# A change to a kernel

A Trainium2 kernel in Tile. Each change is traced through the code before it is run; then its result is given, and at the end why.

## The inputs

From the reference program:

~~~python
D_MODEL = 1024
BATCH = 1
SEQ = 512
DEPTH = 1
F32 = jnp.float32
CHUNK = 64
N_BRANCH = 4
BRANCH_WIDTH = D_MODEL
EPS = 1e-6
SSM_HEAD_DIM = 64
SSM_HEADS = BRANCH_WIDTH // SSM_HEAD_DIM
SSM_GROUPS = 4
SSM_STATE = 128
SSM_CONV = 4
SSM_XBC = BRANCH_WIDTH + 2 * SSM_GROUPS * SSM_STATE
LRU_BLOCKS = 16
LRU_BLOCK = BRANCH_WIDTH // LRU_BLOCKS
LRU_CONV = 4
LRU_C = 8.0
RET_HEADS = 8
RET_QK_DIM = 64
RET_V_DIM = BRANCH_WIDTH // RET_HEADS
RET_QK = RET_HEADS * RET_QK_DIM
ROPE_BASE = 10000.0
RWKV_HEAD = 64
RWKV_HEADS = BRANCH_WIDTH // RWKV_HEAD
RWKV_W_LORA = 64
RWKV_A_LORA = 64
RWKV_G_LORA = 128
RWKV_IN = 3 * BRANCH_WIDTH + RWKV_W_LORA + RWKV_A_LORA + RWKV_G_LORA
RWKV_LN_EPS = 64e-5
D_FF = 256 * ((8 * D_MODEL // 3 + 255) // 256)
FFN_CONV = 3
IN_SPLITS = (BRANCH_WIDTH, SSM_XBC, SSM_HEADS,
             BRANCH_WIDTH, BRANCH_WIDTH,
             RET_QK, RET_QK, BRANCH_WIDTH, BRANCH_WIDTH,
             RWKV_IN,
             N_BRANCH * D_MODEL)
def setup_inputs(seed=0):
    out = dict(first_inputs(seed))
    for name, value in second_inputs(seed + 1).items():
        if name != "x":
            out[name + "_2"] = value
    return out
def setup_inputs(seed=0):
    import zlib
    import numpy as np
    out = dict(_drawn_inputs(seed))
    spreads = {}
    factors = {'mix_norm_2': 8.0,
     'w_in_2': 5.684,
     'a_cmp_pos_k_2': 8.0,
     'a_cmp_w1_k_2': 8.0,
     'a_cmp_w2_k_2': 8.0,
     'a_cmp_pos_v_2': 8.0,
     'a_cmp_w1_v_2': 8.0,
     'a_cmp_w2_v_2': 8.0,
     'b_sinks_2': 64.0,
     'c_q_norm_2': 8.0,
     'c_w_q_up_2': 8.0,
     'c_kv_norm_2': 8.0,
     'c_w_kv_up_2': 8.0,
     'w_branch_gate_2': 8.0,
     'w_branch_a_2': 7.421,
     'w_branch_b_2': 8.0,
     'w_branch_c_2': 8.0,
     'w_out_2': 5.061,
     'ffn_norm_2': 52.82,
     'ple_norm_2': 64.0,
     'w_ple_gate_2': 39.464,
     'p_2': 8.0,
     'w_ple_proj_2': 8.0}
    for name, (base, spread) in spreads.items():
        noise = np.random.default_rng([zlib.crc32(name.encode()), seed]).standard_normal(out[name].shape)
        drawn = base * np.exp(spread * noise) if base else spread * noise
        out[name] = __import__('jax').numpy.asarray(drawn.astype(out[name].dtype))
    for name, factor in factors.items():
        out[name] = (out[name] * factor).astype(out[name].dtype)
    return out
~~~

## The kernel

This version passes the check below. Parts that the changes do not touch are left out, as marked.

~~~python
import itertools
import math
from contextlib import ExitStack
import concourse.bass as bass
import concourse.tile as tile
from concourse import mybir
from concourse.masks import make_identity
from concourse._compat import with_exitstack
F32 = mybir.dt.float32
F32R = mybir.dt.float32r
I32 = mybir.dt.int32
AF = mybir.ActivationFunctionType
ALU = mybir.AluOpType
AX = mybir.AxisListType
PSUM = bass.MemoryType.PSUM
DRAM = bass.MemoryType.DRAM
P = 128
S = 512
D = 1024
KC = D // P
EPS = 1e-6
FF1 = 2816
NFF = FF1 // P
# ... lines 24 to 29 stand in the diff
GC = math.sqrt(2.0 / math.pi)
def _param_layout():
    sizes = [
        ("norm_mix", 8), ("ssm_conv_w", 64), ("ssm_conv_b", 16), ("ssm_norm", 8), ("ssm_d", 8),
        ("lru_conv_w", 32), ("lru_conv_b", 8), ("lru_b_a", 8), ("lru_b_i", 8), ("lru_lam", 8),
        ("ret_norm", 8), ("rwkv_mu", 26), ("rwkv_w0", 8), ("rwkv_a0", 8), ("rwkv_k_k", 8),
        ("rwkv_k_a", 8), ("rwkv_r_k", 8), ("rwkv_ln_w", 8), ("rwkv_ln_b", 8), ("norm_ffn", 8),
        ("ffn_conv_w", 132), ("ffn_conv_b", 44), ("norm_final", 8),
        ("mix_norm_2", 16), ("ffn_norm_2", 16), ("ple_norm_2", 16), ("c_q_norm_2", 4),
# ... lines 39 to 59 left out
class Unit:
    def __init__(self, b, pool, T, n, sc, keys, mask, mw, v, out, gate=None, sink=None, add=False, done=None):
        self.__dict__.update(locals())
    def scores(self):
        b, n = self.b, self.n
        pt = b.psum()
        for lo, hi, prods in self.keys:
            for i, (q, k) in enumerate(prods):
# ... lines 68 to 70 left out
    def softmax(self):
# ... lines 72 to 74 left out
        mx, sm = b.t2("a2", T), b.t2("a2", T)
        nc.vector.tensor_reduce(mx, s, axis=AX.X, op=ALU.max)
        if self.sink is None:
            b.ts(mx, mx, -self.sc)
        else:
            b.ts(mx, mx, self.sc)
            b.tt(mx, mx, self.sink, ALU.max)
            es = b.t2("a2", T)
# ... lines 83 to 85 left out
        self.P = b.pt_(self.pool, "P")
# ... lines 87 to 89 left out
        if self.sink is not None:
            b.add(sm, sm, es)
        nc.vector.reciprocal(sm, sm)
        if self.gate is not None:
            b.mul(sm, sm, self.gate)
        self.coef = sm
    def transposes(self):
        b, w = self.b, self.T * self.n
        pt = b.psum()
# ... lines 99 to 101 left out
        b.act(self.PT[:, :w], pt[:, :w], AF.Copy)
    def values(self):
        b, T = self.b, self.T
        po = b.plt()
        nb = self.n // P
        for t in range(T):
            for k in range(nb):
                b.mm(po[:, 64 * t:64 * t + 64], self.PT[:, (t * nb + k) * P:(t * nb + k + 1) * P], self.v[t][k],
                     start=k == 0, stop=k == nb - 1)
        if self.add:
            for t in range(T):
                b.stt(self.out, po[:, 64 * t:64 * t + 64], self.coef[:, t:t + 1], self.out, ALU.mult, ALU.add)
        else:
            b.mul(self.out.rearrange("p (t d) -> p t d", t=T), po[:, :64 * T].rearrange("p (t d) -> p t d", t=T),
                  self.coef[:, :, None].to_broadcast([P, T, 64]))
        if self.done is not None:
            self.done()
class B:
    def __init__(self, ctx, tc, ap):
# ... lines 121 to 123 left out
        self.wr = e(tc.tile_pool(name="wr", bufs=NWR))
        self.wh = e(tc.tile_pool(name="wh", bufs=3))
        self.tiny = e(tc.tile_pool(name="tiny", bufs=4))
        self.hp = e(tc.tile_pool(name="hp", bufs=1, reuse_waits="tile"))
        self.pj = e(tc.tile_pool(name="pj", bufs=2, space=PSUM))
        self.ps = e(tc.tile_pool(name="ps", bufs=4, space=PSUM))
        self.pl = e(tc.tile_pool(name="pl", bufs=2, space=PSUM))
        self.dr = e(tc.tile_pool(name="dr", bufs=1, space=DRAM))
        self.n = 0
    def name(self, s):
        self.n += 1
        return f"{s}{self.n}"
    def act(self, out, in_, f, bias=0.0, scale=1.0, accum=None):
        if accum is None:
            return self.nc.scalar.activation(out, in_, f, bias=bias, scale=scale)
        return self.nc.scalar.activation(out, in_, f, bias=bias, scale=scale, accum_out=accum)
    def dma(self, out, in_):
        return self.nc.sync.dma_start(out, in_)
    def mm(self, out, lhsT, rhs, start=True, stop=True):
        return self.nc.tensor.matmul(out, lhsT, rhs, start=start, stop=stop)
    def tt(self, out, a, b, op):
        return self.nc.vector.tensor_tensor(out, a, b, op=op)
    def mul(self, out, a, b):
        return self.tt(out, a, b, ALU.mult)
    def add(self, out, a, b):
        return self.tt(out, a, b, ALU.add)
# ... lines 150 to 155 left out
    def stt(self, out, a, s, b, op0=ALU.mult, op1=ALU.mult):
        return self.nc.vector.scalar_tensor_tensor(out, a, s, b, op0=op0, op1=op1)
# ... lines 158 to 160 left out
    def psum(self):
        return self.ps.tile([P, S], F32, tag="ps", name=self.name("ps"))
    def pjt(self):
        return self.pj.tile([P, S], F32, tag="pj", name=self.name("pj"))
    def plt(self):
        return self.pl.tile([P, S], F32, tag="pl", name=self.name("pl"))
    def split(self, hi, lo, src, scale=None):
# ... lines 168 to 174 left out
        raw = self.wr.tile([P, 1024], F32, tag="wr", name=self.name("wr"))
        self.dma(raw[:, :n], src)
        hi = self.wh.tile([P, 1024], F32R, tag="whi", name=self.name("whi"))
        lo = self.wh.tile([P, 1024], F32R, tag="wlo", name=self.name("wlo"), bufs=2)
# ... lines 179 to 181 left out
        (wh, wl), (xh, xl) = ws, xs
        self.mm(out, wh, xh, start=first, stop=False)
        self.mm(out, wh, xl, start=False, stop=False)
        self.mm(out, wl, xh, start=False, stop=last)
    def pmm(self, w, off, x, kc, m=P):
        (hi, lo), (xh, xl) = w, x
        pt = self.pjt()
# ... lines 189 to 192 left out
    def proj(self, src, x, kc=KC, m=P):
        return self.pmm(self.wtile(src, kc * m), 0, x, kc, m)
# ... lines 195 to 199 left out
    def rstd_rows(self, sq, dst, n=D):
        pt = self.psum()
# ... lines 202 to 210 left out
        pr = self.psum()
# ... lines 212 to 217 left out
        self.act(e, ax, AF.Exp, scale=-1.0)
# ... lines 219 to 268 left out
    def first_norm(self):
        self.new_h()
        with self.tc.tile_pool(name="n1", bufs=1, reuse_waits="tile") as pool:
# ... lines 272 to 288 left out
    def rwkv_setup(self, pool):
        nc = self.nc
        self.rk = {}
# ... lines 292 to 295 left out
        self.PC = self.cp1.tile([P, 8, 8], F32, name="PC")
        self.NPC = self.cp1.tile([P, 8, 8], F32, name="NPC")
# ... lines 298 to 317 left out
        self.act(t, ps, AF.Copy, scale=self.dpar["mu1"][:, ch:ch + 1])
# ... lines 319 to 325 left out
        self.act(self.sg, t, AF.Tanh, scale=0.5)
# ... lines 327 to 333 left out
    def rwkv_core(self, pool, p):
# ... lines 335 to 339 left out
        rk = self.rk
# ... lines 341 to 343 left out
        self.act(u, psw, AF.Tanh, bias=self.dpar["w0h"][:, p:p + 1], scale=0.5)
# ... lines 345 to 348 left out
        self.act(Pt, cum, AF.Exp, scale=-CDEC)
        self.act(cum, cum, AF.Exp, scale=CDEC)
# ... lines 351 to 355 left out
        self.act(a, psa, AF.Tanh, bias=self.dpar["a0h"][:, p:p + 1], scale=0.5)
# ... lines 357 to 359 left out
        self.act(sq, k, AF.Square, scale=self.par("rwkv_k_k", p))
# ... lines 361 to 369 left out
        KR = pool.tile([P, 8, 2, 64], F32, tag="KR", name=self.name("KR"), bufs=2)
# ... lines 371 to 375 left out
        self.act(a, a, AF.Identity, scale=self.par("rwkv_k_a", p), bias=self.dpar["ka1"][:, p:p + 1])
# ... lines 377 to 390 left out
        BO = pool.tile([P, 8, 2, 64], F32, tag="BO", name=self.name("BO"))
        KV = pool.tile([P, 8, 64], F32, tag="KV", name=self.name("KV"))
        AR = pool.tile([P, 8, 2, 64], F32, tag="AR", name=self.name("AR"))
        yield
        for hf in range(2):
            bd = self.bd[hf]
            h4 = slice(4 * hf, 4 * hf + 4)
            for src, n in ((kk, "b"), (k, "k")):
                for h in range(2):
                    q = slice(64 * h, 64 * h + 64)
                    self.mul(bd[n][q, :, q], c3(src)[q, h4], c3(cum)[q, h4])
            ps1, ps2 = self.psum(), self.psum()
            for i in range(4):
                nc.tensor.transpose(ps1[:, i * P:(i + 1) * P], bd["b"][:, i], self.ident)
            bN = pool.tile([P, 4, P], F32, tag="bN", name=self.name("bN"), bufs=2)
            self.act(bN.rearrange("p c t -> p (c t)"), ps1, AF.Copy)
            self.dma(rk["bN"][p][:, h4], bN)
# ... lines 408 to 410 left out
            self.act(kN.rearrange("p c t -> p (c t)"), ps2, AF.Copy)
            g1, g2 = self.psum(), self.psum()
            for i in range(4):
                self.mm(g1[:, i * P:(i + 1) * P], bd["b"][:, i],
                        KR[:, 4 * hf + i].rearrange("p a t -> p (a t)"))
            m = self.con["maskb"].rearrange("p (a t) -> p a t", a=2)
            g4 = lambda t: t.rearrange("p (c a t) -> p c a t", c=4, a=2)
            self.mul(AR[:, h4], g4(g1), m[:, None].to_broadcast([P, 4, 2, 64]))
            for i in range(4):
                self.mm(g2[:, i * P:(i + 1) * P], bd["k"][:, i],
                        KR[:, 4 * hf + i].rearrange("p a t -> p (a t)"))
            m = self.con["maskk"].rearrange("p (a t) -> p a t", a=2)
            for h in range(2):
                q = slice(64 * h, 64 * h + 64)
                self.mul(bd["br"][q, :, :, q], g4(g2)[q], m[q, None].to_broadcast([64, 4, 2, 64]))
            yield
            bo, kv = self.psum(), self.psum()
            for i in range(4):
                c = 4 * hf + i
# ... lines 430 to 433 left out
            self.act(BO[:, h4].rearrange("p c a t -> p (c a t)"), bo, AF.Copy)
            self.mul(KV[:, h4], kv[:, :256].rearrange("p (c t) -> p c t", c=4),
                     self.PC[:, p, h4, None].to_broadcast([P, 4, 64]))
            yield
        self.dma(rk["AR"][p], AR)
        for h in range(2):
            q = slice(64 * h, 64 * h + 64)
            self.dma(rk["A"][(2 * p + h) * 8:(2 * p + h) * 8 + 8].rearrange("c s t -> s c t"), AR[q, :, 0, :])
        self.dma(rk["BO"][p], BO)
        self.dma(rk["KV"][p], KV)
        yield
    def rwkv_inverse(self, pool):
        nc = self.nc
        T, Ad = self.rk["T"], self.rk["A"]
# ... lines 448 to 450 left out
        half = lambda b: slice(32 * b, 32 * b + 32)
# ... lines 452 to 478 left out
        q = lambda e: slice(32 * e, 32 * e + 32)
# ... lines 480 to 484 left out
        for k in range(4):
# ... lines 486 to 490 left out
            pw = self.psum()
# ... lines 492 to 494 left out
                nc.vector.tensor_copy(bw[q(e), :, q(e)], pw[q(e), :256].rearrange("p (g t) -> p g t", g=8))
            yield
            px = self.psum()
            for g in range(8):
                self.mm(px[:, 32 * g:32 * g + 32], bw[:, g], xr[:, 1, 8 * k + g])
            self.act(o[:, 8 * k:8 * k + 8].rearrange("p g t -> p (g t)"), px[:, :256], AF.Copy, scale=-1.0)
        for e in range(4):
            self.dma(rows(T[:, :32, 32:], e), o[q(e)])
# ... lines 503 to 565 stand in the diff
        mean = t8("om")
        nc.vector.tensor_reduce(mean, o, axis=AX.X, op=ALU.add)
        self.ts(mean, mean, 1.0 / 64)
        self.sub(o, o, mean[:, :, None].to_broadcast([P, 8, 64]))
        sq = pool.tile([P, 8, 64], F32, tag="osq", name=self.name("osq"))
        self.act(sq, o, AF.Square)
        ss = t8("oss")
        nc.vector.tensor_reduce(ss, sq, axis=AX.X, op=ALU.add)
# ... lines 574 to 580 stand in the diff
                self.mm(pt[q, c * 64:(c + 1) * 64], o[q, c], self.ident[q, q])
        t = pool.tile([P, S], F32, tag="ot", name=self.name("ot"))
        self.act(t, pt, AF.Identity, scale=self.par("rwkv_ln_w", p), bias=self.par("rwkv_ln_b", p))
# ... lines 584 to 590 stand in the diff
    def conv4(self, pool, ps, w, n, ch, b, tag, bufs=2, taps=4):
        t = pool.tile([P, S], F32, tag=tag, name=self.name(tag), bufs=bufs)
        col = lambda j: w[:, j * n + ch:j * n + ch + 1]
        self.act(t, ps, AF.Identity, scale=col(taps - 1), bias=b)
        for j in range(1, taps):
            self.stt(t[:, j:], ps[:, :S - j], col(taps - 1 - j), t[:, j:], ALU.mult, ALU.add)
        return t
    def lru(self, pool, c, y):
        nc = self.nc
        e = lambda tag, bufs=1: pool.tile([P, S], F32, tag=tag, name=self.name(tag), bufs=bufs)
        ps = self.proj(self.w1(26 + 2 * c + 1), self.h)
# ... lines 602 to 606 left out
        pr, pi = self.psum(), self.psum()
        self.mm(pr, wg[:, 0], xc)
        self.mm(pi, wg[:, 1], xc)
        w = e("lw")
        self.act(w, pr, AF.Tanh, bias=self.dpar["bah"][:, c:c + 1], scale=0.5)
        sp = self.dpar["sp4"][:, c:c + 1]
        self.act(w, w, AF.Identity, scale=sp, bias=sp)
        ti = e("lti")
        self.act(ti, pi, AF.Tanh, bias=self.dpar["bih"][:, c:c + 1], scale=0.5)
        self.stt(xc, ti, 1.0, xc, ALU.add, ALU.mult)
        a = e("la")
        self.act(a, w, AF.Exp, scale=-1.0)
        self.act(w, w, AF.Tanh)
        self.act(ti, a, AF.Square)
        self.stt(w, ti, 1.0, w, ALU.add, ALU.mult)
        self.act(w, w, AF.Sqrt, scale=0.25)
        self.mul(xc, xc, w)
        hs = e("lh")
        nc.vector.tensor_tensor_scan(hs, a, xc, 0.0, op0=ALU.mult, op1=ALU.add)
        yield
        pg = self.proj(self.w1(26 + 2 * c), self.h)
        g = e("lg")
        self.act(g, pg, AF.Square, scale=math.sqrt(0.044715))
        self.stt(g, g, 1.0, pg, ALU.add, ALU.mult)
        self.act(g, g, AF.Tanh, scale=GC)
        self.stt(g, g, 1.0, pg, ALU.add, ALU.mult)
        yo = e("ly", 2)
        self.stt(yo, hs, 0.5, g)
        self.dma(y[c], yo)
        yield
    def silu_gate(self, pool, ps, tag, tmp, bufs=1):
        z = pool.tile([P, S], F32, tag=tmp[0], name=self.name(tag), bufs=tmp[1])
        self.act(z, ps, AF.Copy, scale=0.5)
        t = pool.tile([P, S], F32, tag=tag, name=self.name(tag), bufs=bufs)
        self.act(t, z, AF.Tanh)
        self.stt(t, t, 1.0, z, ALU.add, ALU.mult)
        return t
    def ssm_setup(self, pool, tmp):
        nc, dr = self.nc, self.dr
        pt = self.proj(self.ap["w_dt"], self.h, m=16)
# ... lines 647 to 654 left out
        pn = self.psum()
        for b in range(4):
            nc.tensor.transpose(pn[:, b * 16:(b + 1) * 16], raw[:, b * P:(b + 1) * P], self.ident[:16, :16])
        x, ax, q1, q2, q3 = (t64("dt%d" % i) for i in range(5))
        nc.vector.tensor_copy(x, pn[:, :64])
# ... lines 660 to 665 left out
        pd = self.psum()
# ... lines 667 to 669 left out
        self.act(dA, pd[:16], AF.Copy, scale=sv[:, 3:4])
# ... lines 671 to 673 left out
        nc.vector.tensor_tensor_scan(cum, self.con["scanm"][:16], dA, 0.0, op0=ALU.mult, op1=ALU.add)
# ... lines 675 to 694 left out
        for src, dst in ((mid, self.midN), (de, self.deN)):
            pq = self.psum()
# ... lines 697 to 700 left out
        dec = pool.tile([16, 4], F32, name="sdec")
        self.add(dec, tot[:, :, 0], tot[:, :, 1])
# ... lines 703 to 710 left out
    def ssm_conv(self, pool, i, ch, tag, bufs):
        ps = self.proj(self.w1(i), self.h)
        t = self.conv4(pool, ps, self.dpar["scw"], 16, ch, self.dpar["scb"][:, ch:ch + 1], "scv", 2)
        th = pool.tile([P, S], F32, tag="stmp", name=self.name("sth"), bufs=2)
# ... lines 715 to 718 left out
    def ssm_group(self, pool, g, y):
        nc = self.nc
        base = 42 + 6 * g
        blk = lambda b: slice(b * P, (b + 1) * P)
# ... lines 723 to 728 left out
        bN = pool.tile([P, 4, P], F32, tag="sBN", name=self.name("sBN"))
# ... lines 730 to 741 left out
        for j in range(2):
            px = self.psum()
            for b in range(4):
                nc.tensor.transpose(px[:, blk(b)], xs[j][:, blk(b)], self.ident)
# ... lines 746 to 751 left out
        for b in range(3):
            pst = self.psum()
            self.mm(pst[:, :256], bN[:, b], xde[:, b].rearrange("p h e -> p (h e)"))
# ... lines 755 to 761 left out
        for j in range(2):
            ch = 2 * g + j
            py = self.plt()
            for e in range(2):
# ... lines 766 to 768 left out
                for b in range(4):
                    self.ts(row[:, blk(b)], row[:, blk(b)], self.midN[:, b, h:h + 1], 0.0, ALU.subtract, ALU.min)
                self.act(row, row, AF.Exp)
                self.mul(row, row, cb.rearrange("p b l -> p (b l)"))
                for b in range(4):
                    self.mm(py[64 * e:64 * e + 64, blk(b)], xdt[:, b, 2 * j + e], row[:, blk(b)])
            po = self.psum()
            for b in range(1, 4):
                self.mm(po[:, blk(b)], hp[:, b - 1, 2 * j:2 * j + 2].rearrange("p h e -> p (h e)"), cT[:, blk(b)])
# ... lines 778 to 781 left out
            self.stt(yt, xs[j], self.par("ssm_d", ch), py, ALU.mult, ALU.add)
            self.mul(er[:, P:], er[:, P:], po[:, P:])
            self.add(yt[:, P:], yt[:, P:], er[:, P:])
            z = self.silu_gate(pool, self.proj(self.w1(base + 4 + j), self.h), "sz", ("stmp", 2))
# ... lines 786 to 794 left out
    def rope(self, pool, ps, cos, sin, half, rows, tag, bufs=1, tmp=(("ropr", 1), ("rops", 1))):
        raw = pool.tile([P, S], F32, tag=tmp[0][0], name=self.name("rr"), bufs=tmp[0][1])
        self.act(raw[:rows], ps[:rows], AF.Copy)
# ... lines 798 to 808 left out
    def stack(self, pool, src, e, tag, bufs=1):
        t = pool.tile([P, S], F32R, tag=tag, name=self.name(tag), bufs=bufs)
        q, o = slice(64 * e, 64 * e + 64), slice(64 - 64 * e, 128 - 64 * e)
        self.act(t[q], src[q], AF.Copy)
        self.tt(t[o], src[q], t[q].bitcast(F32), ALU.subtract)
        return t
    def dup(self, pool, src, e, tag, bufs=1):
        th = pool.tile([P, S], F32R, tag=tag + "h", name=self.name(tag), bufs=bufs)
        tl = pool.tile([P, S], F32R, tag=tag + "l", name=self.name(tag), bufs=bufs)
        q, o = slice(64 * e, 64 * e + 64), slice(64 - 64 * e, 128 - 64 * e)
        self.act(th[q], src[q], AF.Copy)
        self.act(th[o], src[q], AF.Copy)
        self.tt(tl[q], src[q], th[q].bitcast(F32), ALU.subtract)
        self.tt(tl[o], src[q], th[q].bitcast(F32), ALU.subtract)
        return th, tl
    def ret_pair(self, pool, j, y):
        nc = self.nc
        base = 66 + 4 * j
        blk = lambda b: slice(b * P, (b + 1) * P)
        q = self.rope(pool, self.proj(self.w1(base), self.h), self.con["cos"], self.con["sin"], 32, P, "rq")
        yield
        k = self.rope(pool, self.proj(self.w1(base + 1), self.h), self.con["cos"], self.con["sin"], 32, P, "rk")
# ... lines 831 to 833 left out
        wv = [self.wtile(self.ap["w_rv"][2 * j + hf]) for hf in range(2)]
        for b in range(4):
            o = pv[b // 2][:, (b % 2) * 256:(b % 2) * 256 + 256]
            for kc in range(KC):
                wh, wl = wv[kc // 4]
                ws = slice((kc % 4) * 256, (kc % 4 + 1) * 256)
                self.mm3(o, (self.h[0][kc][:, blk(b)], self.h[1][kc][:, blk(b)]), (wh[:, ws], wl[:, ws]),
                         kc == 0, kc == KC - 1)
            if b % 2:
                yield
        for i in range(2):
            self.act(vN[:, 2 * i:2 * i + 2].rearrange("p b e -> p (b e)"), pv[i], AF.Copy)
        for e in range(2):
            h = 2 * j + e
            dec = pool.tile([P, S], F32, tag="rdec", name=self.name("rdec"), bufs=1)
            self.dma(dec, self.ap["ret_decay"][h])
            ks = self.stack(pool, k, e, "rks")
            qh, ql = self.dup(pool, q, e, "rqd")
            pr = pool.tile([P, 1280], F32, tag="rpr", name=self.name("rpr"))
# ... lines 853 to 862 stand in the diff
                    self.mm(py[:, blk(l)], pr[:, off[i] + (l - i) * P:off[i] + (l - i + 1) * P], vN[:, i, e * P:(e + 1) * P],
                            start=i == 0, stop=i == l)
            yield
            p3 = py.rearrange("p (b e) -> p b e", b=4)
            t4 = lambda tag: self.tiny.tile([P, 4], F32, tag=tag, name=self.name(tag))
            mean = t4("rm")
            nc.vector.tensor_reduce(mean, p3, axis=AX.X, op=ALU.add)
            self.ts(mean, mean, 1.0 / P)
# ... lines 871 to 878 left out
            self.mul(yc, yc, rs[:, :, None].to_broadcast([P, 4, P]))
            pt = self.psum()
            for b in range(4):
                nc.tensor.transpose(pt[:, blk(b)], yc[:, b], self.ident)
            g = self.silu_gate(pool, self.proj(self.w1(base + 2 + e), self.h), "rg", ("rops", 1))
            self.stt(g, pt, self.par("ret_norm", h), g)
            self.dma(y[h], g)
            yield
# ... lines 887 to 893 stand in the diff
            self.dma(t, y[c])
# ... lines 895 to 906 stand in the diff
            else:
                self.stt(th, th, 1.0, pb, ALU.add, ALU.mult)
                self.add(self.merged[j], self.merged[j], th)
            yield
    def norm_in(self, pool, c, x, w, acc, tag="nsq", bufs=2):
        if c == 0:
            self.act(acc, x, AF.Square)
        else:
# ... lines 915 to 917 left out
        if w is not None:
# ... lines 919 to 922 left out
    def spill(self):
        return self.dr.tile([KC, P, S], F32, name=self.name("xs"))
    def out_proj(self, pool, w, m, xres, gain, g0, tag="xr", bufs=4):
        self.new_h()
        acc = pool.tile([P, S], F32, tag=tag, name=self.name("acc"), bufs=bufs)
        xs = self.spill()
        for j in range(KC):
            po = self.proj(w[j], m)
            xr = pool.tile([P, S], F32, tag=tag, name=self.name("xr"), bufs=bufs)
            self.dma(xr, xres[j])
            self.add(xr, po, xr)
            self.dma(xs[j], xr)
            self.norm_in(pool, j, xr, self.par(gain, g0 + j), acc, tag, bufs)
        self.new_row(acc)
        self.x = xs
    def ffn(self, up, down, conv, pool, done, mid=None):
        groups = ((0, 8), (8, 16), (16, 22))
        t2 = lambda tag, bufs=2: pool.tile([P, S], F32, tag=tag, name=self.name(tag), bufs=bufs)
        xa = [pool.tile([P, S], F32, tag="xa", name=self.name("xa"), bufs=KC) for _ in range(KC)]
        fw, fb = PAR["ffn_conv_w"][0], PAR["ffn_conv_b"][0]
        def ups(q):
            lo, hi = groups[q]
            g = tuple([pool.tile([P, S], F32R, tag=t, name=self.name(t), bufs=16) for _ in range(lo, hi)]
                      for t in ("gh", "gl"))
            for c in range(lo, hi):
                pv = self.proj(up[2 * c], self.h)
                v = t2("fv")
# ... lines 950 to 952 left out
                pg = self.proj(up[2 * c + 1], self.h)
                z = t2("fg")
                self.mul(z, pg, self.row)
                th = t2("fth")
                if conv:
                    z = self.conv4(pool, z, self.dpar["fcw"], 44, NFF + c, self.dpar["fcb"][:, NFF + c:NFF + c + 1],
                                   "fcg", 1, 3)
                    self.act(th, z, AF.Tanh)
                else:
                    self.act(th, z, AF.Tanh, scale=0.5)
                self.stt(th, th, 1.0, z, ALU.add, ALU.mult)
                self.mul(th, th, v)
                self.split(g[0][c - lo], g[1][c - lo], th, scale=None if conv else 0.5)
            return g
        def downs(q, g):
            lo, hi = groups[q]
            for j in range(KC):
                pt = self.proj(down[j][:, lo * P:hi * P], g, kc=hi - lo)
# ... lines 971 to 976 left out
        if mid is not None:
# ... lines 978 to 983 left out
    def embeddings(self, pool):
        self.emb = [self.spill() for _ in range(2)]
        for i in range(2):
            ph, pl = [], []
            for u in range(2):
                t = pool.tile([P, S], F32, tag="fv", name=self.name("pT"), bufs=2)
                self.dma(t, self.ap["pT"][i][:, u])
                ph.append(pool.tile([P, S], F32R, tag="gh", name=self.name("ph"), bufs=16))
                pl.append(pool.tile([P, S], F32R, tag="gl", name=self.name("pl"), bufs=16))
                self.split(ph[u], pl[u], t)
            for j in range(KC):
                pp = self.proj(self.ap["w_pp"][KC * i + j], (ph, pl), 2)
                t = pool.tile([P, S], F32, tag="fg", name=self.name("fg"), bufs=2)
                self.act(t, pp, AF.Copy)
                self.dma(self.emb[i][j], t)
                yield
    def mid_norm(self, pool, xa, acc):
        row = pool.tile([P, S], F32, name="mrow")
        fill = self.embeddings(pool)
        self.rstd_rows(acc, row)
        for _ in range(4):
            next(fill)
# ... lines 1006 to 1008 left out
        for c in range(KC):
            self.stt(xa[c], xa[c], self.par("norm_final", c), row)
            self.dma(self.x[c], xa[c])
            self.norm_in(pool, c, xa[c], self.par("mix_norm_2", c), acc2)
            next(fill)
        _drain(fill)
        self.new_row(acc2)
    def block1(self, dbg=None):
        tc = self.tc
        ys = [self.dr.tile([KC, P, S], F32, name=f"y{m}") for m in range(4)]
        def drain(g):
            for _ in g:
                pass
        def chain(gs):
            for g in gs:
                yield from g
        def weave(main, fill, ratio):
            n, live = 0.0, True
            for _ in main:
                n += 1.0 / ratio
                while live and n >= 1.0:
                    live = next(fill, self) is not self
                    n -= 1.0
            return fill
        with tc.tile_pool(name="r1", bufs=1, reuse_waits="tile") as pool, tc.tile_pool(name="lr", bufs=1, reuse_waits="tile") as lp:
# ... lines 1034 to 1036 left out
            drain(self.rwkv_proj(pool, 0))
            for p in range(8):
                fill = chain(([self.rwkv_proj(pool, p + 1)] if p < 7 else []) + [self.lru(lp, p, ys[1])])
                drain(weave(self.rwkv_core(pool, p), fill, R1W))
        with tc.tile_pool(name="sm", bufs=1, reuse_waits="tile") as sp, ExitStack() as st:
            with tc.tile_pool(name="s0", bufs=1, reuse_waits="tile") as tmp:
                self.ssm_setup(sp, tmp)
            ip = st.enter_context(tc.tile_pool(name="iv", bufs=1, reuse_waits="tile"))
            rp = st.enter_context(tc.tile_pool(name="rt", bufs=1, reuse_waits="tile"))
            fill = chain([f for g in range(4) for f in (self.ssm_group(sp, g, ys[0]), self.ret_pair(rp, g, ys[2]))])
            inv = self.rwkv_inverse(ip)
            drain(weave(inv, fill, 1.0))
            drain(fill)
            ssrow = self.cp1.tile([P, S], F32, name="ssrow")
            self.rstd_rows(self.ssacc, ssrow)
        with tc.tile_pool(name="bp", bufs=1, reuse_waits="tile") as bp:
            self.xp = bp
# ... lines 1054 to 1088 stand in the diff
            def done(j, x):
                self.norm_in(pool, j, x, None, acc)
                xa.append(x)
            if dbg:
                for m in range(4):
                    self.dma(dbg["y%d" % m], ys[m])
                self.dma(dbg["xa"], self.x)
            self.ffn(self.ap["ffn_up"], self.ap["ffn_down"], True, pool, done, lambda: self.rope_tables(pool))
# ... lines 1097 to 1112 left out
    def rope_tables(self, tmp):
# ... lines 1114 to 1116 left out
        pos = tmp.tile([P, S], F32, name="posf")
        nc.vector.tensor_copy(pos, pi32)
# ... lines 1119 to 1122 left out
        for _ in range(3):
            q = 2.0 ** (math.floor(math.log2(rest)) - 9)
            parts.append(math.floor(rest / q) * q)
            rest -= parts[-1]
        parts.append(rest)
        self.rope_t = {}
        for n, i in (("64", 0), ("32", 2)):
            ang = tmp.tile([P, S], F32, tag="ang", name="ang" + n)
            k = tmp.tile([P, S], F32, tag="angk", name="angk" + n)
            self.ts(ang, pos, fr[:, i:i + 1])
            for unit in (4096.0, 1.0):
                self.ts(k, ang, 1.0 / (2.0 * math.pi * unit), magic, ALU.mult, ALU.add)
                self.ts(k, k, magic, unit, ALU.subtract, ALU.mult)
                for c in parts:
                    self.stt(ang, k, -c, ang, ALU.mult, ALU.add)
# ... lines 1138 to 1143 left out
            self.ts(wrap, k, math.pi, 2.0 * math.pi, ALU.is_gt, ALU.mult)
# ... lines 1145 to 1150 left out
    def rope_load(self, pool, n, row):
        out = []
        for d in self.rope_t[n]:
            t = pool.tile([P, S], F32, tag="csr", name=self.name("csr"), bufs=2)
            self.dma(t, d)
            if row is not None:
                self.mul(t, t, row)
            out.append(t)
        return out
    def t2(self, tag, n=2, bufs=12):
# ... lines 1161 to 1165 left out
    def rope2(self, pool, pt, cs, half, tag="ra", bufs=2):
        o = pool.tile([P, S], F32, tag=tag, name=self.name("ro"), bufs=bufs)
        self.act(o, pt, AF.Copy)
        sw = pool.tile([P, S], F32, tag="rb", name=self.name("rb"), bufs=2)
# ... lines 1170 to 1176 left out
    def row_evac(self, pool, pt, tag="ra", bufs=2, rows=P):
# ... lines 1178 to 1180 left out
    def to_tokens(self, pool, src, tag, rows=P, n=P, bufs=1):
        pt = self.psum()
# ... lines 1183 to 1186 left out
        self.act(t[:, :, :rows], pt[:, :4 * n].rearrange("p (b n) -> p b n", b=4)[:, :, :rows], AF.Copy)
        return t
    def compress(self, pool, i, src, kv, out):
        nc = self.nc
        pos = pool.tile([P, 2, 16], F32, tag="cpos", name=self.name("cpos"))
        self.dma(pos, self.ap["cmp_pos"][2 * i + kv])
        cc = pool.tile([P, 16, 2, 32], F32, tag="kd", name=self.name("cc"), bufs=4)
        nc.vector.memset(cc[:, :, :, 31:32], 0.0)
        for lp in range(2):
            for g in range(2):
                q = slice(64 * g, 64 * g + 64)
                v = src[q]
                v = bass.AP(tensor=v.tensor, offset=v.offset + lp, ap=[v.ap[0], [2, 16], [16, 31]])
                self.add(cc[64 * lp:64 * lp + 64, :, g, :31], v, pos[q, lp, :, None].to_broadcast([64, 16, 31]))
# ... lines 1201 to 1203 left out
            w = self.wr.tile([P, 1024], F32, tag="wr", name=self.name("wr"))
# ... lines 1205 to 1212 left out
        self.act(g, x, AF.Square, scale=math.sqrt(0.044715))
        self.stt(g, g, 1.0, x, ALU.add, ALU.mult)
        self.act(g, g, AF.Tanh, scale=GC)
        self.stt(g, g, 1.0, x, ALU.add, ALU.mult)
        yield
        pt = self.psum()
# ... lines 1219 to 1223 left out
    def attn_a_setup(self, pool, i):
# ... lines 1225 to 1227 left out
        pj = lambda c: self.proj(wi(c), self.h)
# ... lines 1229 to 1247 left out
        for g in range(2):
            kd.append([pool.tile([P, 2, S], F32R, tag="kd", name=self.name("kd"), bufs=4) for _ in range(2)])
# ... lines 1250 to 1287 left out
        self.act(gN, gl, AF.Tanh, scale=0.5)
# ... lines 1289 to 1321 left out
        pt = self.psum()
# ... lines 1323 to 1325 left out
    def attn_a(self, pool, o):
        nc, a = self.nc, self.A
        sc = 64 ** -0.5
        blk = lambda b: slice(b * P, (b + 1) * P)
        oN = self.new_on(pool)
        for j in range(4):
# ... lines 1332 to 1352 left out
            po = self.plt()
# ... lines 1354 to 1375 left out
    def attn_b_setup(self, pool, i):
        w = self.ap["w_in2"]
        pj = lambda c: self.proj(w[i * 20 + c], self.h)
# ... lines 1379 to 1388 left out
        for c in range(4):
            b["q"].append(self.dr.tile([P, S], F32, name=self.name("dq")))
# ... lines 1391 to 1393 left out
    def attn_b(self, pool, i, o):
        a = self.Bb
        sc = 64 ** -0.5
        blk = lambda b: slice(b * P, (b + 1) * P)
# ... lines 1398 to 1417 left out
    def attn_c_setup(self, pool, i):
        w = self.ap["w_in2"]
        pj = lambda c: self.proj(w[i * 20 + c], self.h)
# ... lines 1421 to 1430 left out
        for n, c0, gn in (("q", 16, "c_q_norm_2"), ("k", 18, "c_kv_norm_2")):
            xs, sq = [], []
            for u in range(2):
                x = self.row_evac(pool, pj(c0 + u))
                sq.append(pool.tile([P, S], F32, tag="rb", name=self.name("rb"), bufs=2))
# ... lines 1436 to 1441 left out
            for u in range(2):
                self.stt(xs[u], xs[u], self.par(gn, 2 * i + u), row)
                hi.append(pool.tile([P, S], F32R, tag="c%sh" % n, name=self.name("ch"), bufs=2))
                lo.append(pool.tile([P, S], F32R, tag="c%sl" % n, name=self.name("cl"), bufs=2))
# ... lines 1446 to 1449 left out
        for c in range(2):
            c_["pe"].append(self.dr.tile([P, S], F32, name=self.name("dpe")))
# ... lines 1452 to 1455 left out
    def attn_c(self, pool, i, o):
        nc, a = self.nc, self.C
        sc = 96 ** -0.5
        blk = lambda b: slice(b * P, (b + 1) * P)
# ... lines 1460 to 1511 left out
    def gates2(self, pool, i):
        for j in range(3 * KC):
            pg = self.proj(self.ap["w_bg"][i * 24 + j], self.h)
# ... lines 1515 to 1531 left out
    def block2(self):
        tc = self.tc
        with tc.tile_pool(name="cp2", bufs=1, reuse_waits="tile") as self.cp2:
# ... lines 1535 to 1537 left out
    def weave(self, main, fill, ratio):
        n, live = 0.0, True
        for _ in main:
            n += 1.0 / ratio
            while live and n >= 1.0:
                live = next(fill, self) is not self
                n -= 1.0
    def layer2(self, i, last):
        tc = self.tc
        drain, chain = _drain, _chain
        with tc.tile_pool(name="at", bufs=1, reuse_waits="tile") as pool:
            drain(self.attn_a_setup(pool, i))
            oa = self.new_o(pool)
            self.gs = []
            gates = self.gates2(pool, i)
            fill = chain([self.attn_b_setup(pool, i), self.attn_c_setup(pool, i), itertools.islice(gates, NG)])
            self.weave(self.attn_a(pool, oa), fill, 2.0)
            drain(fill)
# ... lines 1556 to 1558 left out
            fill = self.branch2(pool, i, 0, oa, gates)
            self.weave(self.attn_b(pool, i, ob), fill, 1.0)
            drain(fill)
            oc = self.new_o(pool)
            fill = self.branch2(pool, i, 1, ob, gates)
            self.weave(self.attn_c(pool, i, oc), fill, 2.2)
            drain(fill)
            drain(self.branch2(pool, i, 2, oc, gates))
# ... lines 1567 to 1572 left out
        with tc.tile_pool(name="ff2", bufs=1, reuse_waits="tile") as pool:
# ... lines 1574 to 1587 left out
            for j in range(KC):
                pg = self.proj(self.ap["w_pg"][KC * i + j], h)
# ... lines 1590 to 1592 left out
                pp = pool.tile([P, S], F32, tag="fv", name=self.name("pp"), bufs=2)
# ... lines 1594 to 1610 left out
    for _ in g:
# ... lines 1612 to 1623 left out
def tile_two_blocks(ctx: ExitStack, tc: tile.TileContext, ap):
# ... lines 1625 to 1627 left out
    with tc.tile_pool(name="cp1", bufs=1, reuse_waits="tile") as b.cp1:
# ... lines 1629 to 1631 left out
def _np_consts(np):
# ... lines 1633 to 1650 left out
    dec = np.exp(lg[:, None, None] * np.abs(lf - sp)) * (lf // 64 >= sp // 64) * 64 ** -0.5
# ... lines 1652 to 1675 left out
def _arrays(np, i):
# ... lines 1677 to 1731 left out
    pos = np.stack([np.stack([v["a_cmp_pos_" + t][l] for t in "kv"]) for l in range(2)])
    pos = pos.reshape(4, 16, 2, 64).transpose(0, 3, 2, 1)
# ... lines 1734 to 1777 left out
~~~

## The check

Each version is built for the chip and then run in the instruction-level simulator with its race detector on. The run must end, and the outputs must be finite and agree with the reference within bounds. A version can fail by a data race, a semaphore race, a deadlock, NaN or inf, wrong values, a read of memory that it has not written, or a refusal by the build. The simulator fills memory that was never written with NaN and refuses most reads of bytes that still belong to an earlier tile. Tile gives a tile its slot at its first write; tiles of one tag take their slots in the order in which the code first writes them, while other ready work may be reordered; a deadlock over slots is found when the kernel is built.

## Change 1, to the kernel above

~~~diff
--- before.py
+++ after.py
@@ -24,6 +24,9 @@
 NW2 = 3
 NWR = 3
 NG = 6
+NG1 = 4
+SLOTS = 3
+R2W = 0.7
 R1W = 1.0
 NP = {"P": 3, "PT": 2}
 CDEC = 0.5 * math.exp(-0.5)
@@ -503,63 +506,73 @@
         yield
     def rwkv_scan_setup(self, pool):
         self.zb = []
-        for i in range(2):
+        for i in range(SLOTS):
             t = {}
-            for n in ("ka", "rt", "rb", "tt"):
-                t[n] = pool.tile([P, 4, P], F32, name=f"zb_{n}{i}")
+            for n, sh in (("kr", [P, 4, 2, P]), ("rb", [P, 4, P]), ("tt", [P, 4, P])):
+                t[n] = pool.tile(sh, F32, name=f"zb_{n}{i}")
                 self.nc.gpsimd.memset(t[n], 0.0)
             self.zb.append(t)
     def rwkv_load(self, pool, p, hf):
-        rk, z = self.rk, self.zb[p % 2]
+        rk, z = self.rk, self.zb[p % SLOTS]
         h4 = slice(4 * hf, 4 * hf + 4)
         for h in range(2):
             q = slice(64 * h, 64 * h + 64)
             o = (2 * p + h) * 8 + 4 * hf
             self.dma(z["tt"][q, :, q], rk["T"][o:o + 4].rearrange("c s t -> s c t"))
-            self.dma(z["ka"][q, :, q], rk["KR"][p][q, h4, 0, :])
-            self.dma(z["rt"][q, :, q], rk["KR"][p][q, h4, 1, :])
+            self.dma(z["kr"][q, :, :, q], rk["KR"][p][q, h4])
             self.dma(z["rb"][q, :, q], rk["AR"][p][q, h4, 1, :])
-        bN = pool.tile([P, 4, P], F32, tag="sbN", name=self.name("sbN"), bufs=2)
-        BO = pool.tile([P, 4, 2, 64], F32, tag="sBO", name=self.name("sBO"), bufs=2)
-        KV = pool.tile([P, 4, 64], F32, tag="sKV", name=self.name("sKV"), bufs=2)
+        bN = pool.tile([P, 4, P], F32, tag="sbN", name=self.name("sbN"), bufs=SLOTS)
+        BO = pool.tile([P, 4, 2, 64], F32, tag="sBO", name=self.name("sBO"), bufs=SLOTS)
+        KV = pool.tile([P, 4, 64], F32, tag="sKV", name=self.name("sKV"), bufs=SLOTS)
         self.dma(bN, rk["bN"][p][:, h4])
         self.dma(BO, rk["BO"][p][:, h4])
         self.dma(KV, rk["KV"][p][:, h4])
         return z, bN, BO, KV
-    def rwkv_step(self, pool, p, c, st, ld, po):
+    def rwkv_step(self, pool, p, c, st, ld, bank):
         z, bN, BO, KV = ld
         i = c % 4
-        s64 = lambda tag, bufs=4: pool.tile([P, 64], F32, tag=tag, name=self.name(tag), bufs=bufs)
+        s64 = lambda tag: pool.tile([P, 64], F32, tag=tag, name=self.name(tag),
+                                    bufs=2 * SLOTS if tag == "st" else SLOTS + 1)
         if c == 0:
             Z = BO[:, 0, 0, :]
         else:
-            pz = self.psum()
-            self.mm(pz[:, :64], z["ka"][:, i], st)
+            pz = bank[:, 0:64]
+            self.mm(pz, z["kr"][:, i, 0], st)
             Z = s64("Z")
-            self.add(Z, pz[:, :64], BO[:, i, 0, :])
-        pu = self.psum()
-        self.mm(pu[:, :64], z["tt"][:, i], Z)
+            self.add(Z, pz, BO[:, i, 0, :])
+        pu = bank[:, 64:128]
+        self.mm(pu, z["tt"][:, i], Z)
         U = s64("U")
-        self.act(U, pu[:, :64], AF.Copy)
-        o = po[:, c * 64:(c + 1) * 64]
+        self.act(U, pu, AF.Copy)
+        ns = None
+        if c < 7:
+            if c == 0:
+                t2 = KV[:, 0]
+            else:
+                t2 = s64("t2")
+                self.stt(t2, st, self.PC[:, p, c:c + 1], KV[:, i], ALU.mult, ALU.add)
+            pn = bank[:, 128:192]
+            self.mm(pn, bN[:, i], U)
+            ns = s64("st")
+            self.stt(ns, pn, self.NPC[:, p, c:c + 1], t2, ALU.mult, ALU.add)
+        o = bank[:, 256 + 64 * i:320 + 64 * i]
         self.mm(o, z["rb"][:, i], U, start=True, stop=c == 0)
         if c:
-            self.mm(o, z["rt"][:, i], st, start=False, stop=True)
-        if c == 7:
-            return None
-        if c == 0:
-            t2 = KV[:, 0]
-        else:
-            t2 = s64("t2")
-            self.stt(t2, st, self.PC[:, p, c:c + 1], KV[:, i], ALU.mult, ALU.add)
-        pn = self.psum()
-        self.mm(pn[:, :64], bN[:, i], U)
-        ns = s64("st")
-        self.stt(ns, pn[:, :64], self.NPC[:, p, c:c + 1], t2, ALU.mult, ALU.add)
+            self.mm(o, z["kr"][:, i, 1], st, start=False, stop=True)
         return ns
-    def rwkv_half(self, o, po, ld, hf):
-        h4 = slice(4 * hf, 4 * hf + 4)
-        self.add(o[:, h4], po.rearrange("p (c t) -> p c t", c=8)[:, h4], ld[2][:, :, 1, :])
+    def rwkv_scan(self, pool, p, y):
+        o = pool.tile([P, 8, 64], F32, tag="o", name=self.name("o"), bufs=SLOTS)
+        st = None
+        for hf in range(2):
+            ld = self.rwkv_load(pool, p, hf)
+            bank = self.psum()
+            for c in range(4 * hf, 4 * hf + 4):
+                st = self.rwkv_step(pool, p, c, st, ld, bank)
+                yield
+            h4 = slice(4 * hf, 4 * hf + 4)
+            self.add(o[:, h4], bank[:, 256:].rearrange("p (c t) -> p c t", c=4), ld[2][:, :, 1, :])
+        self.rwkv_out(pool, p, o, y)
+        yield
     def rwkv_out(self, pool, p, o, y):
         nc = self.nc
         t8 = lambda tag: self.tiny.tile([P, 8], F32, tag=tag, name=self.name(tag))
@@ -574,7 +587,7 @@
         rs = t8("ors")
         self.rsqrt(rs, ss, 1.0 / 64, 64e-5)
         self.mul(o, o, rs[:, :, None].to_broadcast([P, 8, 64]))
-        pt = self.psum()
+        pt = self.plt()
         for c in range(8):
             for h in range(2):
                 q = slice(64 * h, 64 * h + 64)
@@ -584,7 +597,7 @@
         bv = pool.tile([P, S], F32, tag="obv", name=self.name("obv"))
         self.dma(bv, self.rk["bv"][p])
         self.add(t, t, bv)
-        pg = self.psum()
+        pg = self.plt()
         self.mm(pg, self.g2[:, p * P:(p + 1) * P], self.sg)
         self.mul(t, t, pg)
         self.dma(y[p], t)
@@ -853,10 +866,11 @@
             off = (0, 512, 896, 1152)
             for i in range(4):
                 n = S - i * P
+                w = max(n, 256)
                 pt = self.psum()
-                self.mm(pt[:, :n], ks[:, blk(i)], qh[:, i * P:], start=True, stop=False)
-                self.mm(pt[:, :n], ks[:, blk(i)], ql[:, i * P:], start=False, stop=True)
-                self.mul(pr[:, off[i]:off[i] + n], pt[:, :n], dec[:, :n])
+                self.mm(pt[:, :w], ks[:, blk(i)], qh[:, S - w:], start=True, stop=False)
+                self.mm(pt[:, :w], ks[:, blk(i)], ql[:, S - w:], start=False, stop=True)
+                self.mul(pr[:, off[i]:off[i] + n], pt[:, w - n:w], dec[:, :n])
             py = self.plt()
             for l in range(4):
                 for i in range(l + 1):
@@ -887,7 +901,14 @@
     def new_y(self, pool):
         return tuple([pool.tile([P, S], F32R, tag=t, name=self.name(t), bufs=KC) for _ in range(KC)]
                      for t in ("yh", "yl"))
-    def branch(self, pool, m, y, norm=None):
+    def gates1(self, pool):
+        for j in range(4 * KC):
+            pg = self.proj(self.ap["w_gate"][j], self.h)
+            th = pool.tile([P, S], F32, tag="gth", name=self.name("gth"), bufs=NG1)
+            self.act(th, pg, AF.Tanh, scale=0.5)
+            self.gs.append(th)
+            yield
+    def branch(self, pool, m, y, gates, norm=None):
         yh, yl = self.new_y(pool)
         for c in range(KC):
             t = pool.tile([P, S], F32, tag="yraw", name=self.name("yraw"), bufs=2)
@@ -895,12 +916,11 @@
             if norm is not None:
                 self.stt(t, t, self.par(norm[0], c), norm[1])
             self.split(yh[c], yl[c], t)
-            if c % 2:
+        for j in range(KC):
+            if len(self.gs) < NG1:
+                next(gates, None)
                 yield
-        for j in range(KC):
-            pg = self.proj(self.ap["w_gate"][m * KC + j], self.h)
-            th = pool.tile([P, S], F32, tag="gth", name=self.name("gth"), bufs=2)
-            self.act(th, pg, AF.Tanh, scale=0.5)
+            th = self.gs.pop(0)
             pb = self.proj(self.ap["w_branch"][m * KC + j], (yh, yl))
             if m == 0:
                 self.stt(self.merged[j], th, 1.0, pb, ALU.add, ALU.mult)
@@ -1054,35 +1074,27 @@
             self.merged = [self.xp.tile([P, S], F32, tag="x", name=self.name("mg"), bufs=KC) for _ in range(KC)]
             with tc.tile_pool(name="r2", bufs=1, reuse_waits="tile") as pool:
                 self.rwkv_scan_setup(pool)
-                fill = chain([self.branch(bp, 0, ys[0], ("ssm_norm", ssrow)), self.branch(bp, 1, ys[1]),
-                              self.branch(bp, 2, ys[2])])
+                self.gs = []
+                gates = self.gates1(bp)
+                fill = chain([itertools.islice(gates, NG1), self.branch(bp, 0, ys[0], gates, ("ssm_norm", ssrow)),
+                              self.branch(bp, 1, ys[1], gates), self.branch(bp, 2, ys[2], gates)])
                 def scans():
-                    for pp in range(4):
-                        prs = (2 * pp, 2 * pp + 1)
-                        pos = [self.plt(),
-                               self.plt()]
-                        os = [pool.tile([P, 8, 64], F32, tag="o", name=self.name("o"), bufs=2) for _ in prs]
-                        st = [None, None]
-                        for hf in range(2):
-                            lds = [self.rwkv_load(pool, p, hf) for p in prs]
-                            for c in range(4 * hf, 4 * hf + 4):
-                                for i, p in enumerate(prs):
-                                    st[i] = self.rwkv_step(pool, p, c, st[i], lds[i], pos[i])
-                                yield
-                            for i in range(2):
-                                self.rwkv_half(os[i], pos[i], lds[i], hf)
-                        for i, p in enumerate(prs):
-                            self.rwkv_out(pool, p, os[i], ys[3])
+                    todo, live, n = list(range(8)), [], 0
+                    while todo or live:
+                        if todo and len(live) < SLOTS and (n % 3 == 0 or not live):
+                            live.append(self.rwkv_scan(pool, todo.pop(0), ys[3]))
+                        n += 1
+                        for g in list(live):
+                            if next(g, self) is self:
+                                live.remove(g)
                         yield
-                for _ in range(6):
-                    next(fill)
-                drain(weave(scans(), fill, 1.0))
+                drain(weave(scans(), fill, R2W))
                 drain(fill)
-            drain(self.branch(bp, 3, ys[3]))
+            drain(self.branch(bp, 3, ys[3], gates))
             mh, ml = self.new_y(bp)
             for c in range(KC):
                 self.split(mh[c], ml[c], self.merged[c], scale=0.5)
-            self.out_proj(bp, self.ap["w_out"], (mh, ml), self.ap["xT"], "norm_ffn", 0)
+            self.out_proj(bp, self.ap["w_out"], (mh, ml), self.ap["xT"], "norm_ffn", 0, "gth", NG1)
         with tc.tile_pool(name="ff", bufs=1, reuse_waits="tile") as pool:
             acc = pool.tile([P, S], F32, name="acc1")
             xa = []
~~~

### Trace

1. Hunks in order.
 - Constants: `NG1 = 4`, `SLOTS = 3`, `R2W = 0.7`.
 - `rwkv_scan_setup`/`rwkv_load`: three zero-padded sets; `ka` and `rt` merge into `kr` [P,4,2,P]; `sbN`, `sBO`, `sKV` get 3 buffers.
 - `rwkv_step`: pz, pu, pn and the output become columns of one `ps` bank; the state update moves ahead of the output matmuls.
 - `rwkv_scan` replaces `rwkv_half` and the paired loop; tag `o` has 3 buffers.
 - `rwkv_out`: two `psum()` become `plt()`.
 - `ret_pair`: score width at least 256.
 - `gates1`/`branch`: gate tiles are queued in `self.gs`, tag `gth`, 4 buffers.
 - `block1`: new schedule; `out_proj` uses tag `gth` with 4 buffers.

2. The `kr` layout. Does `self.dma(z["kr"][q, :, :, q], rk["KR"][p][q, h4])` match in shape? The destination is [64, 4, 2, 64]. The source tile `KR` is [P, 8, 2, 64], and the removed lines indexed `rk["KR"][p][q, h4, 0, :]`, so the source is also [64, 4, 2, 64]. In the destination, the steps are 256 and 128 elements for counts 4 and 2, which fold to a step of 128 with count 8. Partitions come from dim 0 only, as the Trainium skill's SBUF page requires, and the last dim is contiguous. Index 0 is the former `ka` and index 1 the former `rt`; the step reads `z["kr"][:, i, 0]` for pz and `[:, i, 1]` for the output. The off-diagonal blocks come from the memset in setup, which covers the whole tile, and no DMA touches them. Closed.

3. The schedule by hand. A scan yields at c=0..7 (ticks 0..7 of its life), does its second add and `rwkv_out` on tick 8, and ends on tick 9. Starts: n=0 scan 0, n=3 scan 1, n=6 scan 2. At n=9 three are live at the test, so no start; scan 0 is then removed. At n=12 scans 1 and 2 are live, so scan 3 starts; scan 1 is removed in that same tick. At n=15 scan 4 starts while 2 and 3 are in the list. Can two live scans share `self.zb[p % SLOTS]`? Scan 3 needs set 0, whose last use was scan 0's c=7 at tick 7. All lives are equal and removal is oldest first, so `len(live) < SLOTS` keeps live indices within three consecutive values. Scan 7 uses set 1 after scan 4 has left. Closed.

4. Load tags with 3 buffers. First writes go: 0/hf0 at tick 0, 1/hf0 at 3, 0/hf1 at 4, 2/hf0 at 6, 1/hf1 at 7, 2/hf1 at 10, 3/hf0 at 12, 4/hf0 at 15, 3/hf1 at 16. Each scan holds one set, and the add reading `ld[2]` is emitted before the next `rwkv_load`. The load at 7 needs the set of tick 3, whose add has just been emitted; the load at 10 needs that of tick 4, finished at tick 8. No first write waits for a read that is emitted later. `ld[2]` is `BO` in `return z, bN, BO, KV`, and the slice is [P,4,64] like the target. The tag `o` is first written by the add at ticks 4, 7, 10, 16; by tick 16 scan 0's `o` is finished.

5. State tiles. `st` has 6 buffers. In a step `ns` is written before `self.mm(o, z["kr"][:, i, 1], st, ...)` reads the old state. The worst point has one scan with two and the others with one each, four in all. Even in rotation, the sixth earlier write is at least two ticks old with at most three writes a tick, and a state is last read one tick after its write. `Z`, `U` and `t2` end within their step, so 4 buffers hold. At c=0 `st` is None and is not read, since all three uses are guarded; at c=7 `ns` stays None and nothing follows. Scan 0's state crosses from c=3 to c=4 in the local `st`. Closed.

6. One bank for four roles. Columns: pz 0:64, pu 64:128, pn 128:192, outputs 256+64i up to 512 for i=3. No overlap, and 512 fp32 fill exactly one bank. The question is the written bits: the PSUM page of the Trainium skill says a first matmul clears the bits of the whole bank on the written quadrants, so any start between the two halves of an output sum would lose the first half. For c=5 the emission is pz, pu, pn (each default start), then `self.mm(o, z["rb"][:, i], U, start=True, stop=c == 0)` and directly `start=False, stop=True`. Nothing starts between them; the next start is pz of c=6. Other scans have other banks. Output columns of earlier chunks lose bits, not data, and are never accumulated again. c=0 is a single closed matmul.

7. Could the scheduler move pz of c+1 between the two output matmuls? That pz needs `ns`, which is ready early now that pn comes first. The first output matmul shares the bank with the vector read of pn, and same-bank pairs of different engines within one tensor are serialized in traced order, so it follows that read; pz becomes ready no earlier. The second output matmul reads an old, ready state and stands ahead of pz in priority, and TensorE pairs on one bank keep queue order. This closes on printed order together with that serialization. The same serialization covers ScalarE's copy of pu and VectorE's read of pz against later PE writes, so no bank collision.

8. PSUM slots. Three live scans hold three of four `ps` banks. Scan halves last four ticks, and the add that ends a bank precedes the next `self.psum()`. Branch work uses `pjt` only, and `rwkv_out` now takes two `plt`, whose former holders `pos` are gone. Pools total 2+4+2 = 8 banks, unchanged. No cycle.

9. `ret_pair`. i=0,1,2 have n=512, 384, 256 and w=n, identical to before. i=3: n=128, w=256, `qh[:, 256:]` against `pt[:, :256]`; the wanted queries 384:512 land in `pt[:, 128:256]`, which is `pt[:, w - n:w]`. `dup` fills both partition halves over all columns, so the extra reads are of written data. Correct.

10. Gates. `islice(gates, 4)` queues gates 0..3. Branch 0, j=0: length 4, no draw, pop gate 0. j=1: length 3, draw gate 4, pop 1. The draw's first write needs a fourth slot, and gate 0's tile had its last read emitted in the previous j. Branch 1, j=0 draws gate 11 and pops gate 8; index m*8+j is kept. Gate 31 is drawn at the pop of 28, then `next(gates, None)` returns None, and 29, 30, 31 are popped from the list. All 32 balance and `gs` ends empty. `self.h` is next replaced in `out_proj`, later. Branch 3 follows both drains, so `ys[3]` is written by then. `weave` has no yield, so it runs and returns the rest of `fill`; one trip adds 1.43.

11. `out_proj` on `gth`: `acc`, `xr` and the square share four slots, exactly the shape and count of the default `tag="xr", bufs=4`, and every gate tile is dead. Its allocation sequence is unchanged; only tiles already finished precede it. No name clash in shape, both [P, S] F32.

12. Space. `kr`+`rb`+`tt` give 8 KiB per set, 24 against 16 KiB. The load tags add 5, `o` adds 2, the small tiles 0.5; `gth` adds 4 and tag `xr` of 8 vanishes from `bp`. Net is about +11.5 KiB while `r2` is open. The resident constants and `h` allocation are in omitted lines, so the total cannot be formed. The visible parts (`x` 16, `yh`/`yl` 32, weights 32, `r2` about 55, `yraw` and `gth` 12 KiB) leave room under 208 KiB for `h` and constants, though not proven.

13. Weighing. No fault follows from the printed lines. The riskiest new access is the accumulating output matmul inside a bank that also takes pz, pu and pn starts; it is held by the two adjacent `self.mm(o, ...)` lines. The remaining risks are the unformed SBUF total and scheduling around that pair. The forecast is that the version passes.

Verdict before the run: it passes the check (chance of passing: 86 in 100).

### Result

The version passed the check.

## Why change 1 passed

A near version deadlocked:

~~~text
DeadlockException: Deadlock detected!
Tile gth1854_9844 (needed by I-9845, InstActivation from kernel.py::141) is waiting for a slot of tag 'gth' of pool 'bp' (bufs=4); all of that tag's slots are held by gth1822_9613, gth1831_9679, gth1840_9745, gth1849_9811.
Tile pj1863_9885 (needed by I-9886, InstMatmult from kernel.py::146) is waiting for a slot of tag 'pj' of pool 'pj' (bufs=2); all of that tag's slots are held by pj1853_9819, pj1858_9852.
Tile whi1898_10029 (needed by I-10031, InstActivation from kernel.py::141) is waiting for a slot of tag 'whi' of pool 'wh' (bufs=3); all of that tag's slots are held by whi1861_9881, whi1890_9963, whi1894_9996.
[cut]
~~~

From that version to this one:

~~~diff
--- before.py
+++ after.py
@@ -27,5 +27,5 @@
 NG1 = 4
 SLOTS = 3
-R2W = 2.0
+R2W = 0.7
 R1W = 1.0
 NP = {"P": 3, "PT": 2}
@@ -1078,6 +1078,5 @@
                 gates = self.gates1(bp)
                 fill = chain([itertools.islice(gates, NG1), self.branch(bp, 0, ys[0], gates, ("ssm_norm", ssrow)),
-                              self.branch(bp, 1, ys[1], gates), self.branch(bp, 2, ys[2], gates),
-                              itertools.islice(gates, NG1)])
+                              self.branch(bp, 1, ys[1], gates), self.branch(bp, 2, ys[2], gates)])
                 def scans():
                     todo, live, n = list(range(8)), [], 0
~~~

The place most likely to break is the gate queue. Tag `gth` has `bufs=NG1`, 4 slots, and each tile stays held until a branch reads it. `islice(gates, NG1)` starts with `self.gs` empty and fills 4. After that, `if len(self.gs) < NG1:` draws at most one gate before each `self.gs.pop(0)`. Branch 2 therefore ends with gates 24, 25 and 26 queued, and branch 3 draws 27 and pops 24.

The near version put a second `itertools.islice(gates, NG1)` after branch 2, which draws 27 to 30 on top of those three. That makes seven live tiles on four slots. In the message, `gth1822`, `gth1831`, `gth1840` and `gth1849` fit gates 24 to 27, and `gth1854` fits gate 28. The name steps agree: 9 while a branch projection comes between gates, then 5.

Both `pj` slots, `pj1853` and `pj1858`, are then likely the projections of gates 28 and 29, whose evacuations wait for `gth`. Gate 24 is released only by a branch 3 product, which needs a `pj` tile first written after theirs. This closes the cycle. The rule is slot order within a tag, from the stated check and the message. `R2W` changes only the interleaving. That edit alone was not run.

The trace in hindsight. The forecast was right. Step 10 decided it: from 4 queued, pop k draws gate k+3, gate 31 comes at pop 28, and the queue never exceeds four. Steps 3 to 8 recount correctly: starts at 0, 3, 6, 12 and 15, and at most three scan banks. Step 12 rested on left-out lines for the SBUF total, and the build settles that it fits. Step 7 rested on bank serialization and scheduler priority; the simulator run agrees, but it settles nothing about the chip.

To carry over. When a generator prefetches tiles of one tag ahead of their readers, count queued tiles at every draw, including those left over from the previous phase. A fixed-size prefill fits the tag's slots only on an empty queue if its size equals the tag's bufs.
